# A change to a kernel

A Trainium2 kernel in raw Bass. Each change is traced through the code before it is run; then its result is given, and at the end why.

## The inputs

From the reference program:

~~~python
D_MODEL = 2048
BATCH = 1
SEQ = 256
DEPTH = 2
EPS = 1e-6
NEG = -1e30
QB = 128
MLA_HEADS = 8
MLA_Q_RANK = 384
MLA_KV_RANK = 128
MLA_NOPE = 64
MLA_ROPE = 32
MLA_V = 64
MLA_QK = MLA_NOPE + MLA_ROPE
ROPE_THETA = 10000.0
DIL_HEADS = 12
DIL_HD = 64
DIL_W = DIL_HEADS * DIL_HD
DIL_PATTERNS = ((128, 1), (512, 4), (2048, 16))
N_BUCKETS = 32
BUCKET_MAX_DIST = 1024
ML_HEADS = 4
ML_HD = 192
ML_W = ML_HEADS * ML_HD
ML_CONV = 5
ML_CHUNK = 128
ML_F_BIAS_LO = 3.0
ML_F_BIAS_HI = 6.0
N_GROUPS = 4
EXPERTS_PER_GROUP = 4
N_EXPERTS = N_GROUPS * EXPERTS_PER_GROUP
MOE_TOPK = 2
D_EXPERT = 512
IN_SIZES = (MLA_Q_RANK, MLA_KV_RANK, MLA_ROPE, DIL_W, DIL_W, DIL_W, ML_W, ML_W, ML_W, 4 * ML_HEADS)
C_IN = sum(IN_SIZES)
D_MIX = MLA_HEADS * MLA_V + DIL_W + ML_W
kernel_name = 'hybrid_mla_dilated_mlstm_hmoe_encoder'
~~~

The reference program's inputs, by name, type and shape:

~~~text
x: float32 [1, 256, 2048]
positions: int32 [1, 256]
rel_bias: float32 [32, 12]
norm_mix: float32 [2, 2048]
w_in: float32 [2, 2048, 5168]
mla_norm_cq: float32 [2, 384]
mla_w_uq: float32 [2, 384, 768]
mla_norm_ckv: float32 [2, 128]
mla_w_ukv: float32 [2, 128, 1024]
mla_q_norm: float32 [2, 96]
mla_k_norm: float32 [2, 96]
dil_q_norm: float32 [2, 64]
dil_k_norm: float32 [2, 64]
ml_conv_w: float32 [2, 5, 768]
ml_conv_b: float32 [2, 768]
ml_w_q: float32 [2, 4, 192, 192]
ml_w_k: float32 [2, 4, 192, 192]
ml_gate_bias: float32 [2, 2, 2, 4]
ml_out_norm: float32 [2, 768]
w_out: float32 [2, 2048, 2048]
norm_ffn: float32 [2, 2048]
router_group_w: float32 [2, 2048, 4]
router_group_b: float32 [2, 4]
router_expert_w: float32 [2, 2048, 16]
router_expert_b: float32 [2, 16]
moe_w_gate: float32 [2, 16, 2048, 512]
moe_w_up: float32 [2, 16, 2048, 512]
moe_w_down: float32 [2, 16, 512, 2048]
~~~

## The kernel

This version passes the check below. Parts that the changes do not touch are left out, as marked.

~~~python
from contextlib import ExitStack
import numpy as np
import concourse.bass as bass
from concourse import mybir
F32 = mybir.dt.float32
I32 = mybir.dt.int32
ALU = mybir.AluOpType
ACT = mybir.ActivationFunctionType
AX = mybir.AxisListType.X
P = 128
S = 256
NT = S // P
D = 2048
KT = D // P
DEPTH = 2
# ... lines 16 to 31 left out
NE = NG * EPG
CAP = 64
# ... lines 34 to 121 left out
    def before(self, name, l=0):
# ... lines 123 to 139 left out
def plan_banks():
# ... lines 141 to 194 left out
    for j, bank in zip(TOKENS_EARLY + TOKENS_LATE, (2, 3, 4, 2, 3, 4, 0, 1)):
# ... lines 196 to 200 left out
    for i in range(NE // 2):
# ... lines 202 to 209 left out
        for k in range(KT // 2):
            if k == KT // 4:
                b.once(f"ht1_{i}", 3)
            if i >= 1:
                b.once(f"sc{k}_{i - 1}", SCATTER_BANKS[k])
# ... lines 215 to 217 left out
    for k in range(KT // 2):
        b.once(f"sc{k}_{NE // 2 - 1}", LAST_BANKS[k])
# ... lines 220 to 297 left out
def build(nc, a, consts, onehot, lncount, out):
    with ExitStack() as ctx:
# ... lines 300 to 304 left out
        X = sb("X", [P, KT, S])
# ... lines 306 to 317 left out
        par = sb("par", [P, DEPTH, N_ROW])
        par96 = sb("par96", [CB, DEPTH, N_ROW96])
        brow = sb("brow", [P, DEPTH, 4 * H_M + NG + NE])
# ... lines 321 to 335 left out
        ps = ctx.enter_context(nc.psum_tensor("ps", [P, 8, 512], F32))
# ... lines 337 to 353 left out
        Sw = prf[0:2 * CAP, at + 704:at + 704 + S]
# ... lines 355 to 358 left out
        Y = probf[0:2 * CAP, 0:D]
# ... lines 360 to 373 left out
        rs1 = scr[:, 2024:2040].rearrange("p (a t) -> p a t", t=NT)
        w_rt = scr[:, 2560:2560 + KT * P // GROUPS].rearrange("p (k n) -> p k n", k=KT)
        part_lg = scr[:, 2304:2304 + S]
        diag = scr[:, 1024:1024 + NT * P].rearrange("p (t n) -> p t n", t=NT)
        combT = scr[0:NE, 1536:1536 + S]
        vf = v_mla[:, :, :].rearrange("p t n -> p (t n)")
        maxima = vf[:, 0:4 * S].rearrange("p (b d s) -> p b d s", b=2, d=2)
        hs = scr[:, 0:8 * CAP].rearrange("p (k n) -> p k n", k=4)
        sgs = scr[0:2 * CAP, 512:512 + F_E]
        XG = scr[:, 1024:1024 + KT * 2 * CAP].rearrange("p (k n) -> p k n", k=KT)
        gated = vf[0:2 * CAP, 0:F_E]
        Gm = vf[:, 512:512 + 4 * CAP].rearrange("p (t n) -> p t n", t=NT)
        Gw = vf[:, 768:768 + 4 * CAP].rearrange("p (t n) -> p t n", t=NT)
        sg = scr[:, 2048:3072].rearrange("p (b n) -> p b n", b=2)
        above = vf[:, 0:NT * (1 + NG) * EPG * EPG].rearrange("p (g e f) -> p g e f", e=EPG, f=EPG)
        place = vf[:, 2 * EPG * NE * 2:2 * EPG * NE * 2 + NT * (NG + NE)].rearrange("p (t n) -> p t n", t=NT)
        xnf = XN[:, :, :].rearrange("p k s -> p (k s)")
        mw = ring[:, SLOTS.where("mw"), :]
        w_qk = mw[:, 0:UC].rearrange("p (n b e) -> p n b e", n=2, b=N_UB)
        uc = mw[:, UC:UC + N_UB * S].rearrange("p (b s) -> p b s", b=N_UB)
        mqk = probf[:, 0:6 * S].rearrange("p (n c s) -> p n c s", n=2, c=3)
        oh = probf[0:N_BUCKETS, 0:2 * S]
        rb = probf[0:N_BUCKETS, 2 * S:2 * S + H_D]
        lnc = probf[0:H_D, 4 * S:6 * S]
        fbias = probf[0:H_D, 6 * S:8 * S]
        spare = {IN_XN: xnf, IN_PR: prf[:, at + 1024:at + 1024 + SLOT],
                 IN_BIAS: BIAS[:, :, :].rearrange("p h n -> p (h n)")[:, 0:SLOT]}
        def y_t(k):
            if k < 4:
                return PR[:, k // 2, k % 2 * S:(k % 2 + 1) * S]
            if k < 10:
                return PR[:, :, DQ + (k - 4) * P:DQ + (k - 3) * P]
            return XN[:, k, :]
        def u_raw(c):
            return PR[:, c // (N_UB // NT), MU + c % (N_UB // NT) * S:MU + (c % (N_UB // NT) + 1) * S]
        def parts_of(h):
            lo, hi = h * HD_M, (h + 1) * HD_M
            return [(c, max(lo - c * P, 0), min(hi - c * P, P)) for c in range(lo // P, (hi - 1) // P + 1)]
        def grow(d, j):
            if j == 0:
                return neg_m[:, d, :]
            at = (d * 4 + j - 1) * S
            return probf[0:H_M, at:at + S]
        slot_full = [sem(f"slot_full{s}") for s in range(NSLOT + 3)]
        psum_full = [sem(f"psum_full{b}") for b in range(8)]
        psum_free = [sem(f"psum_free{b}") for b in range(8)]
        dve_steps, act_steps = sem("dve_steps"), sem("act_steps")
        par_in, small_in = sem("par_in"), sem("small_in")
        pieces_in = {name: sem(f"pieces_in_{name}") for name in IN_PIECES}
        halves_in = {f"{n}{j}": sem(f"halves_in_{n}{j}") for n in ("g0", "u0", "g1", "u1", "dn0", "dn1") for j in range(2)}
        x_out, x_back = sem("x_out"), sem("x_back")
        x_in, c0_in = [sem(f"x_in{q}") for q in range(4)], [sem(f"c0_in{q}") for q in range(3)]
        const_in, bias_in, bias_out, pos_in, rw_in, done = map(
            sem, ("const_in", "bias_in", "bias_out", "pos_in", "rw_in", "done"))
        ones_set, ang_set = sem("ones_set"), sem("ang_set")
        stages = {}
        def stage(name, n=1):
            stages[name] = (sem(name), n)
        def signal(name):
            return stages[name][0], 1
        def after(name, l, j=0, i=None, stride=0):
# ... lines 435 to 441 stand in the diff
                        ("ya_sums", 2), ("a1", N_APAIR), ("a2", N_APAIR), ("a3", N_APAIR), ("a4", N_APAIR),
                        ("y_sums", 2), ("t1", N_BPAIR), ("t2", N_BPAIR), ("t4", N_BPAIR),
                        ("e_in", 2), ("e_exp", 2), ("picked", 1), ("flags", 1), ("gm", NE), ("gw", NE // 2),
                        *((f"{n}_piece", pieces - 1) for n, pieces in PIECES.items())):
            stage(name, n)
        def bank(name):
            return ps[:, BANKS.where(name), :]
        def ready(name, l=0):
            return psum_full[BANKS.where(name)], BANKS.before(name, l) + 1
        def freed(name, l=0):
            return psum_free[BANKS.where(name)], BANKS.before(name, l)
        def copied(name, l=0):
            return psum_free[BANKS.where(name)], BANKS.before(name, l) + 1
        def made(name):
            return psum_full[BANKS.where(name)], 1
        def read(name):
            return psum_free[BANKS.where(name)], 1
        def slot(name):
            s = SLOTS.where(name)
            return ring[:, s, :] if s < NSLOT else spare[s]
        def empty(name, l):
            order = [n for n in FRONT + EXPERT if SLOTS.where(n) == SLOTS.where(name)]
            at = order.index(name)
            before = order[at - 1]
            if name == AFTER_SUMS:
                return ready(f"c21_{N_PAIR - 1}", l)
            if at > 0:
                return ready(LAST_READER.get(before, before), l)
            if SLOTS.where(name) == IN_BIAS:
                return copied(f"ds{H_D - 1}", l)
            if SLOTS.where(name) == IN_PR:
                return ready(f"ac12_{N_APAIR - 1}", l)
            if SLOTS.where(name) == IN_XN:
                return ready(f"bc21_{N_BPAIR - 1}", l)
            return ready(LAST_READER[before], l - 1) if l else None
        def loaded(name, l):
            s = SLOTS.where(name)
            return slot_full[s], 16 * (SLOTS.before(name, l) + 1)
        a_sum = X[:, :, :].rearrange("p k s -> p (k s)").rearrange("p (n k s) -> p n k s", n=4, k=HK)
        w_sum = ring[:, SUMS_SLOT, :].rearrange("p (n k c) -> p n k c", n=2, k=HK)
        def w_of(j):
            return slot(f"m{j}").rearrange("p (k c) -> p k c", k=KT)
        y_sum = probf[:, 0:4 * HB * P].rearrange("p (n k s) -> p n k s", n=4, k=HB)
        y_part = [[XN[:, K_A + k * HB:K_A + (k + 1) * HB, t * P:(t + 1) * P] for k in range(2)] for t in range(2)]
        def b_part(u, n):
            return slot(f"B{u}")[:, n * HALF_B:(n + 1) * HALF_B]
        ya_sum = xnf[:, 0:4 * HA * P].rearrange("p (n k s) -> p n k s", n=4, k=HA)
        def ya_pieces(t, kk):
            return (PR[:, kk, 0:2 * S].rearrange("p (k s) -> p k s", k=2)[:, :, t * P:(t + 1) * P],
                    PR[:, t, DQ + 3 * kk * P:DQ + 3 * (kk + 1) * P].rearrange("p (k s) -> p k s", k=3))
        def ya_tile(t, kk, i):
            return ya_pieces(t, kk)[0][:, i, :] if i < 2 else ya_pieces(t, kk)[1][:, i - 2, :]
        def a_part(j, n):
            return slot(f"A{j}")[:, n * HALF_A:(n + 1) * HALF_A]
        def heads(t, off, n, w):
            return PR[:, t, off:off + n * w].rearrange("p (h w) -> p h w", h=n)
        SWEEP_DVE, SWEEP_PE = 4 + 2 * NE, 3 + 3 * NE
        SWEEP_BLOCKS = [(w, half) for half in range(2) for w in ("moe_w_gate", "moe_w_up")] + [("moe_w_down", half) for half in range(2)]
        def wait_alone(eng, semaphore, value):
            value = eng.to_reg(value)
            eng.wait_ge(ones_set, 2)
            eng.wait_ge(semaphore, value)
        def sweep_due(eng):
            return (eng.value_load(fi[0:1, 1:2], min_val=0, max_val=DEPTH), eng.value_load(fi[0:1, 0:1], min_val=0, max_val=1))
        block = ctx.enter_context(nc.Block())
        @block.sync
        def _(sp):
            sp.dma_start(par[:, :, :], a["params"]).then_inc(par_in, 16)
            def load_x(q):
                sp.dma_start(X[:, 4 * q:4 * q + 4, :], a["x_t"][:, 4 * q:4 * q + 4, :]).then_inc(x_in[q], 16)
            def load(name, l, src, width=SLOT):
                due = empty(name, l)
                if due:
                    sp.wait_ge(*due)
                sp.dma_start(slot(name)[:, 0:width], src).then_inc(slot_full[SLOTS.where(name)], 16)
            def load_gate(j, l):
                load(f"g0{j}_0", l, a["moe_w_gate"][l, j, 0])
            for l in range(DEPTH):
                due, part = empty("c0", l), KT // 4 * LAT[0][1]
                if due:
                    sp.wait_ge(*due)
                for q in range(4):
                    if l == 0:
                        load_x(q)
                    sp.dma_start(slot("c0")[:, q * part:(q + 1) * part], a["w_lat0"][l][:, q * part:(q + 1) * part]).then_inc(
                        c0_in[q] if q < 3 else slot_full[SLOTS.where("c0")], 16)
                if l:
                    sp.wait_ge(*ready(f"sc0_{NE // 2 - 1}", l - 1))
# ... lines 530 to 536 left out
                    load(f"m{j}", l, a["w_main"][l, j])
                for j in range(3 * W_D // CH, N_SEQ):
                    load(f"m{j}", l, a["w_main"][l, W_M // CH + j])
                for j in range(N_OUT):
                    if j == 5:
                        sp.wait_ge(*copied(f"do{H_D // 2 - 1}", l))
                        sp.dma_start(w_rt.rearrange("p k c -> p (k c)"), a["w_router"][l]).then_inc(rw_in, 16)
                        load_gate(0, l)
                    load(f"A{j}", l, a["w_out_a"][l, j], width=2 * HALF_A)
                    if j == 6:
                        load_gate(1, l)
                for u in range(N_BPAIR):
                    load(f"B{u}", l, a["w_out_b"][l, u], width=4 * HALF_B)
                gate, up, down = a["moe_w_gate"], a["moe_w_up"], a["moe_w_down"]
                source = {"dn01_0": down[l, 1, 0], "dn10_0": down[l, 0, 1], "dn11_0": down[l, 1, 1], "g00_1": gate[l, 2, 0],
                          "g01_1": gate[l, 3, 0], "u00_1": up[l, 2, 0], "u01_1": up[l, 3, 0], "g10_1": gate[l, 2, 1]}
                def load_piece(reader, q):
                    pieces = PIECES[reader]
                    n = SLOT // pieces
                    last = q == pieces - 1
                    sp.wait_ge(*(ready(f"{reader}_0", l) if last else after(f"{reader}_piece", l, q)))
                    for name, src in source.items():
                        if IN_PIECES[name] == reader:
                            sp.dma_start(slot(name)[:, q * n:(q + 1) * n], src[:, q * n:(q + 1) * n]).then_inc(
                                slot_full[SLOTS.where(name)] if last else pieces_in[name], 16)
                def load_halves(n, w):
                    for half in range(2):
                        for j in range(2):
                            name = f"{n}{j}_{NE // 2 - 1}"
                            if half == 0:
                                sp.wait_ge(*empty(name, l))
                            part = slice(half * (SLOT // 2), (half + 1) * (SLOT // 2))
                            sp.dma_start(slot(name)[:, part], w[j][:, part]).then_inc(
                                halves_in[f"{n}{j}"] if half == 0 else slot_full[SLOTS.where(name)], 16)
                for i in range(NE // 2 - 1):
                    for half in range(2):
                        for n, w in (("g", gate), ("u", up)):
                            for j in range(2):
                                if (n, half, i) != ("g", 0, 0) and f"{n}{half}{j}_{i}" not in IN_PIECES:
                                    load(f"{n}{half}{j}_{i}", l, w[l, 2 * i + j, half])
                    for half in range(2):
                        for j in range(2):
                            if f"dn{half}{j}_{i}" not in IN_PIECES:
                                load(f"dn{half}{j}_{i}", l, down[l, 2 * i + j, half])
                    if i == 0:
                        for q in range(4):
                            load_piece("g0", q)
                            load_piece("u0", q)
                        for n in ("g1", "u1"):
                            for q in range(2):
                                load_piece(n, q)
                e = NE - 2
                for n, w, half in (("g0", gate, 0), ("u0", up, 0), ("g1", gate, 1), ("u1", up, 1), ("dn0", down, 0), ("dn1", down, 1)):
                    load_halves(n, [w[l, e + j, half] for j in range(2)])
                def half_of(w, e, half):
                    return a[w][l, :, half].rearrange("e p c -> e (p c)")[bass.ds(e, 1), :].rearrange("e (p c) -> (e p) c", p=P)
                wait_alone(sp, *after("flags", l))
                runs, due = sweep_due(sp)
                with sp.If(due > 0):
                    with sp.Fori(0, NE) as e:
                        sp.wait_ge(sweep_dve, runs * SWEEP_DVE + 4 + e * 2)
# ... lines 598 to 607 stand in the diff
            pool.dma_start(K[:, :], consts).then_inc(const_in, 16)
            pool.dma_start(oh, onehot).then_inc(bias_in, 16)
            pool.dma_start(lnc, lncount).then_inc(bias_in, 16)
            pool.dma_start(rb, a["rel_bias"]).then_inc(bias_in, 16)
            pool.dma_start(pos_i[:, :], a["positions"][0].rearrange("(t p) -> p t", p=P),
                           allow_slow_non_contiguous=True).then_inc(pos_in, 16)
            pool.dma_start(par96[:, :, :], a["params96"]).then_inc(small_in, 16)
            pool.dma_start(brow[:, :, :], a["biases"].partition_broadcast(P)).then_inc(small_in, 16)
            pool.wait_ge(*copied("bias"))
            pool.dma_start(bias_dram, fbias).then_inc(bias_out, 16)
            pool.wait_ge(bias_out, 16)
            pool.dma_start(BIAS[:, :, :], bass.AP(bias_dram.tensor, 0, [[1, P], [2 * S, H_D], [1, S + P]])).then_inc(bias_out, 16)
            pool.wait_ge(bias_out, 32)
            for l in range(DEPTH):
                if l:
                    for k in range(KT // 2):
                        pool.wait_ge(*copied(f"sc{k}_{NE // 2 - 1}", l - 1))
                    pool.dma_start(x_dram, X[:, :, :]).then_inc(x_out, 16)
                    last = [n for n in EXPERT if SLOTS.where(n) == IN_BIAS][-1]
                    pool.wait_ge(*ready(LAST_READER[last], l - 1))
                    pool.wait_ge(*ready("mu0", l))
                    pool.dma_start(BIAS[:, :, :], bass.AP(bias_dram.tensor, 0, [[1, P], [2 * S, H_D], [1, S + P]])).then_inc(bias_out, 16)
                def load_maxima(h):
                    pool.dma_start(maxima[:, h % 2, :, :].rearrange("p d s -> p (d s)"),
                                   bass.AP(maxima_dram.tensor, h * 2 * S, [[0, P], [1, 2 * S]])).then_inc(maxima_in[h % 2], 16)
                pool.wait_ge(*after("rows_ready", l, 1))
                if l:
                    pool.wait_ge(maxima_in[0], 16 * H_M // 2 * l)
                    pool.wait_ge(maxima_in[1], 16 * H_M // 2 * l)
                pool.dma_start(maxima_dram, neg_m[:, :, :].rearrange("h d s -> h (d s)")).then_inc(maxima_out, 16)
                pool.wait_ge(maxima_out, 16 * (l + 1))
                pool.wait_ge(*ready(f"ao{H_A // 2 - 1}", l))
                load_maxima(0)
                load_maxima(1)
                pool.wait_ge(*ready(f"c12_{N_PAIR - 1}", l))
                if l:
                    pool.wait_ge(x_out, 16 * l)
                pool.dma_start(X[:, :, :], x_dram if l else a["x_t"]).then_inc(x_back, 16)
                for h in range(2, H_M):
                    pool.wait_ge(*after("decayed", l, h - 2))
                    load_maxima(h)
            pool.wait_ge(x_back, 16 * DEPTH)
            pool.wait_ge(bias_out, 32 + 16 * (DEPTH - 1))
        @block.tensor
        def _(pe):
            def mm(o, lhsT, rhs, start=True, stop=True):
                return pe.matmul(o, lhsT, rhs, start=start, stop=stop, skip_group_check=True)
            def keep_running(b, n):
                for _ in range(n):
                    mm(ps[:, b, 0:P], ones[:, :], ones[:, :])
            pe.wait_ge(ones_set, 2)
            keep_running(0, 10)
            def project(name, l, w, t):
                if t == 0:
                    pe.wait_ge(*freed(name, l))
                for k in range(KT):
                    last = mm(bank(name)[:, t * CH:t * CH + w.shape[2]], XN[:, k, t * P:(t + 1) * P], w[:, k, :],
                              k == 0, k == KT - 1)
                if t == NT - 1:
                    last.then_inc(*made(name))
            def attention(kind, pairs, s, l):
# ... lines 669 to 835 left out
            for l in range(DEPTH):
# ... lines 837 to 916 left out
                def step(at):
# ... lines 918 to 926 left out
                    if at in MLA_AT:
                        s = MLA_AT[at]
                        if s == 0:
                            pe.wait_ge(*after("a_n", l))
# ... lines 931 to 971 left out
                def by_token(j):
                    t, g = j // (KT // 4), j % (KT // 4)
                    pe.wait_ge(*freed(f"xt{j}", l))
                    for q in range(4):
                        last = pe.transpose(bank(f"xt{j}")[:, q * P:(q + 1) * P], X[:, 4 * g + q, t * P:(t + 1) * P], ident)
                    last.then_inc(*made(f"xt{j}"))
                def route(j):
# ... lines 979 to 983 left out
                    for k in (2 * j, 2 * j + 1):
                        g = k % GROUPS
                        last = mm(bank("route")[g * n:(g + 1) * n, 0:S], w_rt[:, k, :], X[:, k, :], k < GROUPS, k >= KT - GROUPS)
# ... lines 987 to 1013 left out
                last.then_inc(*made("lg"))
                for j in TOKENS_LATE[1:-1]:
                    by_token(j)
                pe.wait_ge(*copied("ss2", l))
                pe.wait_ge(*freed("rank", l))
                pe.wait_ge(*after("picked", l))
                o = bank("rank")
                mm(o[:, 0:NE], tri, picked[:, 0, 0:NE])
                mm(o[:, NE:2 * NE], ones[:, :], picked[:, 0, 0:NE], True, False)
                mm(o[:, NE:2 * NE], tri, picked[:, 1, 0:NE], False, True).then_inc(*made("rank"))
                pe.wait_ge(*freed("count", l))
                mm(bank("count")[:, 0:NE], ones[:, :], picked[:, 0, 0:NE], True, False)
                mm(bank("count")[:, 0:NE], ones[:, :], picked[:, 1, 0:NE], False, True).then_inc(*made("count"))
                by_token(TOKENS_LATE[-1])
                def gather(i, ns=range(4)):
                    for n in ns:
                        name = f"gx{n}_{i}"
                        pe.wait_ge(*freed(name, l))
                        for t in range(NT):
                            if n == 0:
                                pe.wait_ge(*after("gm", l, NT * i + t))
                            for k in range(4):
                                d = (4 * n + k) * P
                                last = mm(bank(name)[:, k * 2 * CAP:(k + 1) * 2 * CAP], xtok[:, t, d:d + P], Gm[:, t, :], t == 0 and k == 0, t == NT - 1)
                        last.then_inc(*made(name))
                def block_in(name):
                    if name in TAIL:
                        pe.wait_ge(halves_in[name.split("_")[0]], 16 * (l + 1))
                        return
                    if name in IN_PIECES:
                        pe.wait_ge(pieces_in[name], 16 * (PIECES[IN_PIECES[name]] - 1) * (l + 1))
                    pe.wait_ge(*loaded(name, l))
                def expert(n, i, quarters=range(4)):
                    name = f"{n}_{i}"
                    w = [slot(f"{n}{j}_{i}").rearrange("p (k c) -> p k c", k=KT) for j in range(2)]
                    if 0 in quarters:
                        for j in range(2):
                            block_in(f"{n}{j}_{i}")
                        pe.wait_ge(*freed(name, l))
                    for q in quarters:
                        if q == 2 and i == NE // 2 - 1:
                            for j in range(2):
                                pe.wait_ge(*loaded(f"{n}{j}_{i}", l))
                        if n == "g0":
                            pe.wait_ge(*copied(f"gx{q}_{i}", l))
                        for k in range(4 * q, 4 * q + 4):
                            for j in range(2):
                                own_rows = slice(j * CAP, (j + 1) * CAP)
                                last = mm(bank(name)[own_rows, 0:CH], XG[:, k, own_rows], w[j][:, k, :], k == 0, k == KT - 1)
                        if q == 3:
                            last.then_inc(*made(name))
                        elif i == 0 and (q + 1) % (4 // PIECES[n]) == 0:
                            last.then_inc(*signal(f"{n}_piece"))
                def turn_h(half, i):
                    name = f"ht{half}_{i}"
                    pe.wait_ge(*copied(f"u{half}_{i}", l))
                    pe.wait_ge(*freed(name, l))
                    for q in range(2):
                        last = pe.transpose(bank(name)[:, q * 2 * CAP:(q + 1) * 2 * CAP], gated[:, (2 * half + q) * P:(2 * half + q + 1) * P], ident)
                    last.then_inc(*made(name))
                def scatter(i, ks):
                    for k in ks:
                        name = f"sc{k}_{i}"
# ... lines 1077 to 1082 stand in the diff
                    for n in range(4):
                        pe.wait_ge(*copied(f"dy{n}_{i}", l))
                for j in range(NT * KT // 4 - 1):
                    pe.wait_ge(*copied(f"xt{j}", l))
                gather(0, (0, 1))
                for q in range(4):
                    expert("g0", 0, (q,))
                    expert("u0", 0, (q,))
                    if q == 1:
                        pe.wait_ge(*copied(f"xt{NT * KT // 4 - 1}", l))
                    if q < 2:
                        gather(0, (q + 2,))
                for i in range(NE // 2):
                    if i == NE // 2 - 1:
                        wait_alone(pe, *after("flags", l))
                        runs, due = sweep_due(pe)
                    if i:
                        expert("g0", i)
                        expert("u0", i)
                    expert("g1", i)
                    turn_h(0, i)
                    if i == NE // 2 - 1:
                        written(i - 1)
                        scatter(i - 1, range(KT // 4))
                    elif i:
                        gather(i + 1)
                    expert("u1", i)
                    if i == 0:
                        gather(1, (0,))
                        turn_h(1, 0)
                        gather(1, (1,))
                    elif i == NE // 2 - 1:
                        scatter(i - 1, (4, 5))
                        turn_h(1, i)
                        scatter(i - 1, (6, 7))
                    else:
                        written(i - 1)
                        scatter(i - 1, range(KT // 4))
                        turn_h(1, i)
                        scatter(i - 1, range(KT // 4, KT // 2))
                    pe.wait_ge(*freed(f"sw_{i}", l))
                    pe.wait_ge(*after("gw", l, i))
                    for t in range(NT):
                        last = pe.transpose(bank(f"sw_{i}")[0:2 * CAP, t * P:(t + 1) * P], Gw[:, t, :], ident)
                    last.then_inc(*made(f"sw_{i}"))
                    for half in range(2):
                        pe.wait_ge(*copied(f"ht{half}_{i}", l))
                    for half in range(2):
                        if half and i == 0:
                            gather(1, (2, 3))
                        w = [slot(f"dn{half}{j}_{i}").rearrange("p (k c) -> p k c", k=4) for j in range(2)]
                        for j in range(2):
                            block_in(f"dn{half}{j}_{i}")
                        if i == NE // 2 - 1:
                            names = [f"dy{2 * half + q}_{i}" for q in range(2)]
                            for name in names:
                                pe.wait_ge(*freed(name, l))
                            for k in range(4):
                                if k == 2:
                                    for j in range(2):
                                        pe.wait_ge(*loaded(f"dn{half}{j}_{i}", l))
# ... lines 1144 to 1158 left out
                with pe.If(due > 0):
                    i = NE // 2 - 1
                    for name in [f"sc{k}_{i - 1}" for k in range(KT // 2)] + [f"sw_{i}"] + [f"dy{n}_{i}" for n in range(4)]:
# ... lines 1162 to 1231 left out
        def _(dve):
# ... lines 1233 to 1261 left out
            def gained(k, l):
                dve.tensor_scalar(XN[:, k, :], X[:, k, :], pcol(l, R_MIX + k), None, ALU.mult).then_inc(*signal("xg_even"))
# ... lines 1264 to 1336 left out
            for l in range(DEPTH):
# ... lines 1338 to 1446 left out
                dve.tensor_tensor(x2, rtmp[:, 2, :, :, :], rtmp[:, 3, :, :, :], ALU.add).then_inc(*signal("a_roped"))
                dve.wait_ge(*ready("mu0", l))
                weight_sum(0, 0)
                dve.wait_ge(*after("a_sq", l))
                own.did(dve.tensor_reduce(ss_a[:, 0, :, :], t_h(PR[:, :, DK:DK + W_D], H_A), AX, ALU.add))
                dve.tensor_reduce(ss_a[:, 1, :, :], t_h(PR[:, :, DV:DV + W_D], H_A), AX, ALU.add).then_inc(*signal("a_ss"))
                weight_sum(1, 0)
                dve.wait_ge(*after("a_std", l))
# ... lines 1455 to 1457 left out
                dve.tensor_tensor(kv, kv, rstd_a[:, 1, :, :].unsqueeze(3).to_broadcast([P, NT, H_A, QK_A]), ALU.mult).then_inc(*signal("a_n"))
# ... lines 1459 to 1574 left out
                def add_out(name, j):
                    dve.wait_ge(*ready(name, l))
                    x = X[:, 2 * j:2 * j + 2, :].rearrange("p k s -> p (k s)")
# ... lines 1578 to 1602 left out
                def evict_out(name, u):
# ... lines 1604 to 1608 left out
                    one, two = (X[:, 4 * u + 2 * j:4 * u + 2 * j + 2, :].rearrange("p k (t s) -> p k t s", t=2) for j in range(2))
# ... lines 1610 to 1657 left out
                def evict_a(name, u):
# ... lines 1659 to 1663 left out
                    one, two = (X[:, 4 * u + 2 * j:4 * u + 2 * j + 2, :].rearrange("p k (t s) -> p k t s", t=2) for j in range(2))
# ... lines 1665 to 1800 left out
                def add_moe(i, ks):
                    for k in ks:
                        name = f"sc{k}_{i}"
                        dve.wait_ge(*ready(name, l))
                        x = X[:, 2 * k:2 * k + 2, :].rearrange("p k s -> p (k s)")
# ... lines 1806 to 1831 left out
                do(dve.tensor_tensor(comb[:, :, 0:NE], rt[:, 1, :, :], rt[:, 2, :, :], ALU.add))
                for n in (1, 3):
                    gathered(f"gx{n}_0", n, l)
                for i in range(NE // 2):
                    for half in range(2):
                        dve.wait_ge(*copied(f"g{half}_{i}", l))
                        dve.wait_ge(*ready(f"u{half}_{i}", l))
                        dve.tensor_tensor(gated[:, half * CH:(half + 1) * CH], sgs[:, half * CH:(half + 1) * CH],
                                          bank(f"u{half}_{i}")[0:2 * CAP, 0:CH], ALU.mult).then_inc(*read(f"u{half}_{i}"))
                        if half == 0:
                            if i + 1 < NE // 2:
                                tokens_of_pair(i + 1)
                            for j in range(2):
                                ins = one_hot(Gw[:, :, j * CAP:(j + 1) * CAP], 2 * i + j, comb)
                            ins.then_inc(*signal("gw"))
                        elif 1 <= i < NE // 2 - 1:
                            add_moe(i - 1, range(KT // 4))
                        elif i == NE // 2 - 1:
                            add_moe(i - 1, (4, 5))
                        dve.wait_ge(*ready(f"ht{half}_{i}", l))
                        dve.tensor_copy(hs[:, 2 * half:2 * half + 2, :].rearrange("p k n -> p (k n)"), bank(f"ht{half}_{i}")[:, 0:4 * CAP]).then_inc(*read(f"ht{half}_{i}"))
                        if half == 0 and i == NE // 2 - 1:
                            add_moe(i - 1, range(KT // 4))
                    if i == NE // 2 - 1:
                        add_moe(i - 1, (6, 7))
                    elif i >= 1:
                        add_moe(i - 1, range(KT // 4, KT // 2))
                    dve.wait_ge(*ready(f"sw_{i}", l))
                    dve.tensor_copy(Sw, bank(f"sw_{i}")[0:2 * CAP, 0:S]).then_inc(*read(f"sw_{i}"))
                    for n in (1, 3):
                        dve.wait_ge(*ready(f"dy{n}_{i}", l))
                        dve.tensor_copy(Y[:, n * 512:(n + 1) * 512], bank(f"dy{n}_{i}")[0:2 * CAP, :]).then_inc(*read(f"dy{n}_{i}"))
                runs, due = sweep_due(dve)
                with dve.If(due > 0):
                    dve.scalar_tensor_tensor(comb2, rank[:, :, 0:NE], CAP - 0.5, comb[:, :, 0:NE], ALU.is_gt, ALU.mult).then_inc(sweep_dve, 1)
                    for t in range(NT):
                        ins = dve.tensor_scalar(diag[:, t, :], ident, rstd2[:, t:t + 1], None, ALU.mult)
                    dve.wait_ge(sweep_pe, runs * SWEEP_PE + 1)
                    dve.tensor_copy(combT, ps[0:NE, 0, 0:S]).then_inc(sweep_dve, 1)
                    dve.wait_ge(sweep_pe, runs * SWEEP_PE + 2)
                    dve.wait_ge(sweep_dve, runs * SWEEP_DVE + 1)
                    for b in range(8):
                        ins = dve.tensor_copy(combB[:, 2 * b:2 * b + 2, :].rearrange("p e s -> p (e s)"), ps[:, b, :])
                    ins.then_inc(sweep_dve, 1)
                    dve.wait_ge(sweep_pe, runs * SWEEP_PE + 3)
                    for k in range(KT):
                        ins = dve.tensor_scalar(XN[:, k, :], ps[:, k // 2, k % 2 * S:(k % 2 + 1) * S], pcol(l, R_FFN + k), None, ALU.mult)
                    ins.then_inc(sweep_dve, 1)
                    with dve.Fori(0, NE) as e:
                        dve.wait_ge(sweep_act, runs * NE + 1 + e)
                        for half in range(2):
                            ins = dve.tensor_tensor(hT[:, 2 * half:2 * half + 2, :].rearrange("p k n -> p (k n)"), sg[:, half, :],
                                                    ps[:, 2 * half + 1, :], ALU.mult)
                        ins.then_inc(sweep_own, 1)
                        dve.wait_ge(sweep_own, runs * NE + 1 + e)
                        dve.wait_ge(sweep_dve, runs * SWEEP_DVE + 4 + e * 2)
                        dve.tensor_tensor(hT, hT, combB[:, bass.ds(e, 1), :].to_broadcast([P, 4, S]), ALU.mult).then_inc(sweep_dve, 1)
                        for k in range(KT // 2):
                            dve.wait_ge(sweep_pe, runs * SWEEP_PE + (5 + k // 4) + e * 3)
                            x = X[:, 2 * k:2 * k + 2, :].rearrange("p k s -> p (k s)")
                            ins = dve.tensor_tensor(x, x, ps[:, (4 + k) % 8, :], ALU.add)
# ... lines 1893 to 1898 stand in the diff
                        gained(2 * k, l + 1)
        @block.scalar
        def _(act):
            own = Steps(act, act_steps)
            def do(ins):
                own.did(ins)
                own.wait()
            def gained(k, l):
                act.activation(XN[:, k, :], X[:, k, :], ACT.Copy, scale=pcol(l, R_MIX + k)).then_inc(*signal("xg_odd"))
            act.wait_ge(ones_set, 2)
            own.did(act.activation(scr[:, 2048:2049], ones[:, 0:1], ACT.Copy))
            act.wait_ge(par_in, 16)
            for q in range(4):
                act.wait_ge(x_in[q], 16)
                for k in (4 * q + 1, 4 * q + 3):
                    gained(k, 0)
            def keep(name, l, lo, w):
                act.wait_ge(*ready(name, l))
                for t in range(NT):
                    ins = act.activation(PR[:, t, lo:lo + w], bank(name)[:, t * CH:t * CH + w], ACT.Copy, scale=rstd_x[:, t:t + 1])
                ins.then_inc(*read(name))
            for l in range(DEPTH):
                def attention(kind, pairs, cols, s):
                    if s >= 3:
                        u = s - 3
                        act.wait_ge(*ready(f"{kind}o{u}", l))
                        src = bank(f"{kind}o{u}")[:, 0:S]
                        if kind == "a":
                            act.activation(y_t(u), src, ACT.Copy).then_inc(*read(f"ao{u}"))
                        else:
                            act.activation(y_t(4 + u), src.rearrange("p (t n) -> p t n", t=NT), ACT.Copy).then_inc(*read(f"do{u}"))
                    if 1 <= s <= pairs:
                        u = s - 1
                        for j in range(2):
                            h = 2 * u + j
                            if kind == "a":
                                act.wait_ge(*after("nmax", l, h))
                            else:
                                act.wait_ge(*copied(f"ds{h}", l))
                            for t in range(NT):
                                src = bank(f"as{h}")[:, t * S:(t + 1) * S] if kind == "a" else prob[:, u % 2, j, t, :]
                                ins = act.activation(prob[:, u % 2, j, t, :], src, ACT.Exp, bias=nmx[:, u % 2, j, t:t + 1],
                                                     scale=1.0 if kind == "a" else -1.0, accum_out=psum_p[:, u % 2, j, t:t + 1])
                            if kind == "a":
                                ins.then_inc(*read(f"as{h}"))
                            else:
                                ins.then_inc(*signal("d_exp"))
                    if s < pairs:
                        for j in range(2 if kind == "a" else 1):
                            name, w = f"{kind}t{s}{j}", QK_A if kind == "a" else P
                            act.wait_ge(*ready(name, l))
                            for n in range(2):
                                o, src = qkT[0:w, s % 2, j, n * S:(n + 1) * S], bank(name)[0:w, n * S:(n + 1) * S]
                                if kind == "d" and n == 0:
                                    o, src = (x.rearrange("p (t q) -> p t q", t=NT) for x in (o, src))
                                    src = src[:, :, ::-1]
                                ins = act.activation(o, src, ACT.Copy, scale=cols[n])
                            ins.then_inc(*read(name))
                for q in range(4):
                    act.activation(SQ[:, 4 * q:4 * q + 4, :].rearrange("p k s -> p (k s)"),
                                   X[:, 4 * q:4 * q + 4, :].rearrange("p k s -> p (k s)"), ACT.Square).then_inc(*signal("sq"))
# ... lines 1960 to 1982 left out
                act.wait_ge(*after("a_roped", l))
                own.did(act.activation(PR[:, :, DK:DK + W_D], q_mla, ACT.Square))
                act.activation(PR[:, :, DV:DV + W_D], k_mla, ACT.Square).then_inc(*signal("a_sq"))
                act.wait_ge(*after("a_ss", l))
                act.activation(std_a[:, :, :, :].rearrange("p n t h -> p (n t h)"), ss_a[:, :, :, :].rearrange("p n t h -> p (n t h)"), ACT.Sqrt, bias=eps[:, 0:1], scale=1.0 / QK_A).then_inc(*signal("a_std"))
# ... lines 1988 to 2060 left out
                def decays(h):
                    act.wait_ge(*after("masked", l, h))
                    for d in range(2):
# ... lines 2064 to 2066 left out
                        ends = decay[:, h % 2, d, :].rearrange("p (b n) -> p b n", n=P)[:, ::2, :]
                        ins = act.activation(ends, ends, ACT.Exp)
# ... lines 2069 to 2108 left out
                for n in range(N_OUT):
# ... lines 2110 to 2113 left out
                    act.activation(sq_x[:, n % 2, :], X[:, 2 * j:2 * j + 2, :].rearrange("p k s -> p (k s)"), ACT.Square).then_inc(*signal("sq2"))
# ... lines 2115 to 2137 left out
                for i in range(NE // 2):
# ... lines 2139 to 2144 left out
                    for n in (0, 2):
                        act.wait_ge(*ready(f"dy{n}_{i}", l))
                        act.activation(Y[:, n * 512:(n + 1) * 512], bank(f"dy{n}_{i}")[0:2 * CAP, :], ACT.Copy).then_inc(*read(f"dy{n}_{i}"))
# ... lines 2148 to 2156 left out
                if l + 1 < DEPTH:
                    for k in range(KT // 2):
                        act.wait_ge(*copied(f"sc{k}_{NE // 2 - 1}", l))
# ... lines 2160 to 2167 left out
def laid_out(inputs):
# ... lines 2169 to 2172 left out
    mqk = np.concatenate([tiled(w[n].reshape(DEPTH, W_M, HD_M), HD_M)[:, 0] for n in ("ml_w_q", "ml_w_k")], axis=2)
    def by_chunk(rows):
        tiles = rows.reshape(DEPTH, -1, P, N_OUT, CH).transpose(0, 3, 1, 2, 4).reshape(DEPTH, -1, TILES, P, CH)
        return tiles.transpose(0, 1, 3, 2, 4).reshape(DEPTH, -1, P, SLOT)
    router = np.concatenate([w["router_group_w"], w["router_expert_w"], np.zeros((DEPTH, D, P // GROUPS - NG - NE), np.float32)], axis=2)
    def columns(*rows):
        return np.concatenate([r.reshape(DEPTH, -1, P) for r in rows], axis=1).transpose(2, 0, 1)
# ... lines 2180 to 2182 left out
    biases = np.concatenate([w["ml_gate_bias"].reshape(DEPTH, -1), w["router_group_b"], w["router_expert_b"]], axis=1)
    x_t = w["x"][0].T.reshape(KT, P, S).transpose(1, 0, 2)
    return {"w_lat0": tiled(early[:, :, :LAT[1][0]], LAT[0][1])[:, 0], "w_lat12": tiled(early[:, :, LAT[1][0]:], LAT[1][1]),
            "w_main": tiled(w_in[:, :, D_DQ:C_IN - 4 * H_M], CH), "w_up": up, "w_mqk": mqk,
            "w_out_a": w["w_out"][:, :K_A * P].reshape(DEPTH, K_A, P, N_OUT, CH)[:, list(A_ROWS)].transpose(0, 3, 2, 1, 4).reshape(DEPTH, N_OUT, P, 2 * HALF_A), "w_out_b": w["w_out"][:, K_A * P:].reshape(DEPTH, K_B, P, N_BPAIR, 2, CH).transpose(0, 3, 2, 4, 1, 5).reshape(DEPTH, N_BPAIR, P, 4 * HALF_B), "w_router": tiled(router, P // GROUPS)[:, 0], "params": params, "params96": params96, "biases": biases, "x_t": x_t,
# ... lines 2188 to 2203 left out
~~~

## The check

Each version is built for the chip and then run in the instruction-level simulator with its race detector on. The run must end, and the outputs must be finite and agree with the reference within bounds. A version can fail by a data race, a semaphore race, a deadlock, NaN or inf, wrong values, a read of memory that it has not written, or a refusal by the build. The simulator fills memory that was never written with NaN and refuses most reads of bytes that still belong to an earlier tile.

## Change 1, to the kernel above

~~~diff
--- before.py
+++ after.py
@@ -435,7 +435,7 @@
             s, n = stages[name]
             return s, l * n + (j + 1) + (0 if i is None else i * stride)
         for name, n in (("sq", 4), ("sq_sum", 1), ("xg_even", KT // 2), ("xg_odd", KT // 2), ("rstd_x", 1), ("xn_n", 1), ("a_sums", 1), ("w_sums", 3 * N_PAIR), ("lat_std", 1), ("lat_n", 1),
-                        ("a_roped", 1), ("a_sq", 1), ("a_ss", 1), ("a_std", 1), ("a_n", 1),
+                        ("tail_made", 1), ("tail_added", 1), ("a_roped", 1), ("a_sq", 1), ("a_ss", 1), ("a_std", 1), ("a_n", 1),
                         ("d_sq", 2), ("d_ss", 2), ("u_conv", 1), ("v_ones", 1), ("rb", 1), ("d_std", 1), ("d_n", 1), ("nmax", H_A), ("d_exp", H_D), ("p_scaled", H_A + H_D),
                         ("gate_b", 1), ("gate_ln", 2), ("rows_ready", 2), ("em_ready", 1), ("uc_ready", 1),
                         ("masked", H_M), ("decayed", H_M), ("r_ready", H_M), ("m_std", 1), ("o_gate", 1), ("y_ml", 1), ("w_rg", 1), ("sq2", N_OUT), ("acc2", N_OUT),
@@ -598,10 +598,14 @@
                         for n, (w, half) in enumerate(SWEEP_BLOCKS):
                             sp.dma_start(ring[:, n, :], half_of(w, e, half)).then_inc(sweep_load, 16)
                     wait_alone(sp, sweep_dve, runs * SWEEP_DVE + SWEEP_DVE)
-            for k in range(KT // 2):
+            for k in range(KT // 2 - 1):
                 sp.wait_ge(*copied(f"sc{k}_{NE // 2 - 1}", DEPTH - 1))
                 sp.dma_start(out[:, 2 * k:2 * k + 2, :], X[:, 2 * k:2 * k + 2, :]).then_inc(done, 16)
-            sp.wait_ge(done, 16 * KT // 2)
+            sp.wait_ge(*after("tail_added", 0))
+            sp.dma_start(out[:, KT - 2, :], X[:, KT - 2, :]).then_inc(done, 16)
+            sp.wait_ge(*copied(f"sc{KT // 2 - 1}_{NE // 2 - 1}", DEPTH - 1))
+            sp.dma_start(out[:, KT - 1, :], X[:, KT - 1, :]).then_inc(done, 16)
+            sp.wait_ge(done, 16 * (KT // 2 + 1))
         @block.gpsimd
         def _(pool):
             pool.wait_ge(x_in[3], 16)
@@ -1077,6 +1081,8 @@
                         pe.wait_ge(*freed(name, l))
                         for q in range(2):
                             last = mm(bank(name)[:, q * S:(q + 1) * S], Y[:, (2 * k + q) * P:(2 * k + q + 1) * P], Sw)
+                            if q == 0 and (l, i, k) == (DEPTH - 1, NE // 2 - 1, KT // 2 - 1):
+                                last.then_inc(*signal("tail_made"))
                         last.then_inc(*made(name))
                 def written(i):
                     pe.wait_ge(*copied(f"sw_{i}", l))
@@ -1893,6 +1899,13 @@
                         ins.then_inc(sweep_dve, 1)
                     wait_alone(dve, sweep_dve, runs * SWEEP_DVE + SWEEP_DVE)
                 for k in range(KT // 2):
+                    if (l, k) == (DEPTH - 1, KT // 2 - 1):
+                        name = f"sc{k}_{NE // 2 - 1}"
+                        dve.wait_ge(*after("tail_made", 0))
+                        dve.tensor_tensor(X[:, 2 * k, :], X[:, 2 * k, :], bank(name)[:, 0:S], ALU.add).then_inc(*signal("tail_added"))
+                        dve.wait_ge(*ready(name, l))
+                        dve.tensor_tensor(X[:, 2 * k + 1, :], X[:, 2 * k + 1, :], bank(name)[:, S:2 * S], ALU.add).then_inc(*read(name))
+                        break
                     add_moe(NE // 2 - 1, (k,))
                     if l + 1 < DEPTH:
                         dve.wait_ge(*copied(f"sc{k}_{NE // 2 - 1}", l))
~~~

### Trace

1. Hunks in diff order.
 - Stage list: two new semaphores, `tail_made` and `tail_added`, one increment each.
 - `sync`: the final output loop runs k = 0..6. Then `X[:, 14, :]` is stored after `tail_added`, and `X[:, 15, :]` after `copied("sc7_7")`. The last wait is `16 * (KT // 2 + 1)`.
 - `tensor`, in `scatter`: for (l, i, k) = (1, 7, 7) and q = 0 the matmul also increments `tail_made`.
 - `vector`, in the final add loop: for l = 1, k = 7 the single `add_moe` becomes two adds over half a bank each, then `break`.

2. Constants. D = 2048 gives KT = 16 and KT // 2 = 8. NE = 16 gives NE // 2 = 8, so the last pair is i = 7. S = 256, so one fp32 bank of 512 columns (2 KiB) holds columns 0:256 for q = 0 and 256:512 for q = 1. The bank is the one that `b.once(f"sc{k}_{NE // 2 - 1}", LAST_BANKS[k])` gives to `sc7_7`.

3. Stage counts. `after` returns `l * n + (j + 1)` and `signal` increments by 1. `after("tail_made", 0)` is 0 + 1 = 1, and `after("tail_added", 0)` is 1. Are both reached exactly once? The PE condition `(l, i, k) == (DEPTH - 1, NE // 2 - 1, KT // 2 - 1)` with q = 0 holds once over the kernel, given that the last scatter covers k = 7 once, as the passing version's `ready("sc7_7")` also requires. The vector branch is also taken once. No second increment can meet either wait.

4. `done`. Loop trips k = 0, 3 and 6 each add 16, and seven trips give 112. The two extra DMAs add 32, so 144. The wait is 16 × 9 = 144. Each in-flight DMA shares `done`, but the only wait shown is for the complete total, so no partial sum can satisfy it.

5. Output rows. k = 0 stores X tiles 0:2, k = 3 stores 6:8, and k = 6 stores 12:14. The single stores cover 14 and 15. All 16 tiles go out once. `out[:, KT - 2, :]` and `X[:, KT - 2, :]` both have shape [128, 256]. Shapes close.

6. Do the stores see finished adds? Tile 14 = 2k is written by the first add, which carries `tail_added`; `sp` waits for 1 before the DMA. Tile 15 is written by the second add, which carries `read("sc7_7")`, and `sp` waits `copied("sc7_7", 1)`. Each increment sits on the producing instruction, so it marks completion. The second add touches tile 15 only, so it does not overlap the DMA of tile 14.

7. Cycle check. PE issues q = 0, q = 1 with no wait between them; vector waits for q = 0, then for q = 1; `sp` waits for vector. PE does not wait for `tail_added`. No cycle arises. The `break` leaves the k loop at its last trip, and skips only `add_moe` and the `l + 1 < DEPTH` part, which is false at l = 1.

8. Operands of the new adds. `X[:, 14, :]` is [128, 256] fp32 in SBUF, and `bank(name)[:, 0:S]` is [128, 256] fp32 in PSUM. There is one PSUM input and an SBUF output, which is legal for VectorE. Both start at partition 0. Written bits: both scatter matmuls use start = True and stop = True. By the Trainium skill's PSUM page, the q = 1 matmul's `first_mm` clears bits over the bank but leaves the data, so the q = 0 values survive for the read.

9. Now the timing of the first new read. PE runs, for l = 1, i = 7, k = 7:
 `last = mm(bank(name)[:, q * S:(q + 1) * S], ...)` with q = 0, then `last.then_inc(*signal("tail_made"))`, then q = 1 writes `[:, 256:512]`, then `last.then_inc(*made(name))`.
 Vector runs `dve.wait_ge(*after("tail_made", 0))`, then the add reading `bank(name)[:, 0:S]`. Is anything placed between the q = 1 write and this read? The vector wait covers only q = 0. PE has no wait between the two matmuls, and the wait on `ready(name, l)` comes after the first add. Nothing orders them either way.

10. Are disjoint columns enough? Both accesses cover all 128 partitions, hence all four quadrants, and both lie in one 2 KiB bank. The Trainium skill's PSUM page states that a TensorE write and a VectorE read on the same bank and quadrant at once raise `PSUM_COLLISION`, also where the columns are disjoint, and that guarding must be by bank × quadrant rather than by address. Disjoint columns therefore do not close the question.

11. Can the two really meet? q = 0 completes and releases vector while q = 1, already queued right behind it, streams 256 columns. If vector has finished k = 6 and waits at `tail_made`, its add starts during q = 1. If vector lags, the two may miss in time, yet no semaphore imposes this. The base code for the same bank had the whole-bank `ready(name, l)` ahead of the `add_moe` read, which ordered it after q = 1.

12. The second add: it waits `ready("sc7_7")`, which q = 1 carries, so it follows both matmuls. Its `read(name)` increments the bank's free semaphore once, as before. For the earlier X contents of tile 14, PE passed `freed(name, l)` before q = 0, so whatever ordering that wait supplied still stands ahead of `tail_made`. The body of `add_moe` past its view of x is left out. This does not bear on step 9.

13. Two more semaphores count against the 256 on the core, of which some are reserved; the full total cannot be formed because several constants are left out, and nothing printed shows an overflow. The new name `name` in the vector body is assigned before each use in the branch.

14. Weighing. Counts, shapes, output coverage and liveness all close. What remains is the vector read of columns 0:256 of bank `sc7_7` against the unordered PE write of columns 256:512 in the same bank and quadrants. It is present on every run as a missing order, and no other fault comes before it. The forecast is a data race of the PSUM bank kind.

Verdict before the run: it fails with a data race (chance of passing: 6 in 100).

### Result

The version failed with a data race.

~~~text
PsumBankConflict: PSUM bank conflict (core 0): DVE READ(ps) and the earlier PE WRITE(ps) both use PSUM bank 0, partitions 0-31, and nothing orders them: the earlier instruction is PE instruction #6371 and engine DVE is only synchronized with PE instructions through #6370.
Prior Instruction I-9632 :  PE Matmult out=[dt.float32@ps_set+256:[[4096, 128], [1, 256]]] in=[dt.float32@PR_set+4800:[[10344, 128], [1, 256]], dt.float32@prob_set+1920:[[2048, 128], [1, 128]]] start_tensor_calc=True stop_tensor_calc=True tile_size=(128, 128) tile_position=(0, 0)  update:S[psum_full0]++1
Current Instruction I-12693 : DVE TensorTensor wait:S[tail_made]>=1 out=[dt.float32@X_set+3584:[[4096, 128], [1, 256]]] in=[dt.float32@X_set+3584:[[4096, 128], [1, 256]], dt.float32@ps_set:[[4096, 128], [1, 256]]] op=AluOpType.add  update:S[tail_added]++1
~~~

## Trying a fix

Steps 9 and 10 found it: I-12693 waits only `tail_made`, so DVE is ordered through PE #6370, not #6371 (I-9632, `ps_set+256`, bank 0). Its read needs `ready(name, l)`; that leaves `tail_made` without use, while `tail_added` and the split store remain.

~~~diff
--- before.py
+++ after.py
@@ -436,5 +436,5 @@
             return s, l * n + (j + 1) + (0 if i is None else i * stride)
         for name, n in (("sq", 4), ("sq_sum", 1), ("xg_even", KT // 2), ("xg_odd", KT // 2), ("rstd_x", 1), ("xn_n", 1), ("a_sums", 1), ("w_sums", 3 * N_PAIR), ("lat_std", 1), ("lat_n", 1),
-                        ("tail_made", 1), ("tail_added", 1), ("a_roped", 1), ("a_sq", 1), ("a_ss", 1), ("a_std", 1), ("a_n", 1),
+                        ("tail_added", 1), ("a_roped", 1), ("a_sq", 1), ("a_ss", 1), ("a_std", 1), ("a_n", 1),
                         ("d_sq", 2), ("d_ss", 2), ("u_conv", 1), ("v_ones", 1), ("rb", 1), ("d_std", 1), ("d_n", 1), ("nmax", H_A), ("d_exp", H_D), ("p_scaled", H_A + H_D),
                         ("gate_b", 1), ("gate_ln", 2), ("rows_ready", 2), ("em_ready", 1), ("uc_ready", 1),
@@ -1082,6 +1082,4 @@
                         for q in range(2):
                             last = mm(bank(name)[:, q * S:(q + 1) * S], Y[:, (2 * k + q) * P:(2 * k + q + 1) * P], Sw)
-                            if q == 0 and (l, i, k) == (DEPTH - 1, NE // 2 - 1, KT // 2 - 1):
-                                last.then_inc(*signal("tail_made"))
                         last.then_inc(*made(name))
                 def written(i):
@@ -1902,7 +1900,6 @@
                     if (l, k) == (DEPTH - 1, KT // 2 - 1):
                         name = f"sc{k}_{NE // 2 - 1}"
-                        dve.wait_ge(*after("tail_made", 0))
+                        dve.wait_ge(*ready(name, l))
                         dve.tensor_tensor(X[:, 2 * k, :], X[:, 2 * k, :], bank(name)[:, 0:S], ALU.add).then_inc(*signal("tail_added"))
-                        dve.wait_ge(*ready(name, l))
                         dve.tensor_tensor(X[:, 2 * k + 1, :], X[:, 2 * k + 1, :], bank(name)[:, S:2 * S], ALU.add).then_inc(*read(name))
                         break
~~~

Both adds now follow the q = 1 matmul, which carries `made(name)`, so no PE write to the bank is unordered with either read. Tile 14 still leaves on `tail_added`, before tile 15 is added. `done` still totals 144, and one semaphore fewer is used. The remaining risk is a second fault in the X accesses, since the body of `add_moe` is left out; the wait ahead of the adds is likely the one that body starts with, so this weighs little. Chance of passing: 94 in 100.

The patched version passed the check.

The run confirms that ordering both adds behind `ready(name, l)` clears the bank conflict; the patched version was not run on a chip. The patch cures the fault and keeps `tail_added` and the split store. It gives up the add of tile 14 before q = 1 completes. A PE wait on `tail_added` ahead of q = 1 is another place to mend, untested. Two sentences of the forecast say too much. Nothing orders the store of tile 14 ahead of the add of tile 15: `tail_added` lets the store start without waiting for that add, and the two may overlap. The body of `add_moe` is printed up to its view of `x`, with that wait at its head, and only the lines after that are left out.

## Why change 1 failed

The deciding rule is in the Trainium skill's PSUM page: engines must be ordered by bank and quadrant, and disjoint columns do not help. In the passing kernel `add_moe` waited `ready(name, l)`, carried by the q = 1 matmul, before its read.

A chip would be harmed where the two overlap: the page reports `PSUM_COLLISION`, status 1004 and mostly wrong data for the reader.

The trace in hindsight. The forecast was right. Step 9 decided it, by setting the `tail_made` wait against the q = 1 write that follows it, and step 10 closed the escape through disjoint columns. The result bears out step 11: nothing orders the first add after the q = 1 write. The counts recheck and hold in the patched version: 7 × 16 + 32 = 144 = 16 × 9, and tiles 0 to 15 each go out once. Step 12 left open the `add_moe` body and whatever order `freed(name, l)` supplied, and step 13 could not form the semaphore total; neither bears on the fault. No second fault was named, and the patched version showed none.

To carry over. When a change signals after the first of several matmuls into one PSUM bank so that another engine can start early, check whether a later matmul still writes that bank and quadrant. Separate columns do not order the two engines.
